# A change to a kernel

A Trainium2 kernel in Tile. Each change is traced through the code before it is run; then its result is given, and at the end why.

## The inputs

From the reference program:

~~~python
D_MODEL = 1024
BATCH = 1
SEQ = 2048
DEPTH = 1
DEC_BATCH = 1
DEC_SEQ = 64
PAST_LEN = 256
CHUNK = 64
N_PREV_CHUNKS = 8
BAND_PAST = N_PREV_CHUNKS * CHUNK
BAND_LEN = BAND_PAST + CHUNK
N_HEADS = 8
HEAD_DIM = 64
ATTN_DIM = N_HEADS * HEAD_DIM
CONV_DIM = D_MODEL // 2
CONV_K = 31
MAX_REL = 128
FFN_DIM = ((8 * D_MODEL + 3 * 256 - 1) // (3 * 256)) * 256
N_IN = 2 * CONV_DIM + 3 * ATTN_DIM + 2 * D_MODEL
ATTN_SCALE = 1.0 / math.sqrt(HEAD_DIM)
NORM_EPS = 1e-6
NEG_INF = -1e30
kernel_name = "streaming_conformer_conv_band_attn_hybrid"
_drawn_inputs = setup_inputs
def setup_inputs(seed: int = 0) -> dict:
    key = jax.random.key(seed)
    ks = iter(jax.random.split(key, 32))
    f32 = jnp.float32
    cache_len = min(BAND_PAST, PAST_LEN)
    def nrm(shape, scale):
        return jax.random.normal(next(ks), shape, f32) * scale
    return {
        "x_prompt": nrm((BATCH, SEQ, D_MODEL), 1.0),
        "x_sample": nrm((DEC_BATCH, DEC_SEQ, D_MODEL), 1.0),
        "c_prompt": nrm((BATCH, D_MODEL), 1.0),
        "c_sample": nrm((DEC_BATCH, D_MODEL), 1.0),
        "cache_conv": nrm((DEPTH, DEC_BATCH, CONV_K - 1, CONV_DIM), 1.0),
        "cache_k": nrm((DEPTH, DEC_BATCH, cache_len, N_HEADS, HEAD_DIM), 1.0),
        "cache_v": nrm((DEPTH, DEC_BATCH, cache_len, N_HEADS, HEAD_DIM), 1.0),
        "norm1_g": 1.0 + nrm((DEPTH, D_MODEL), 0.02),
        "norm2_g": 1.0 + nrm((DEPTH, D_MODEL), 0.02),
        "w_ada": nrm((DEPTH, D_MODEL, 6 * D_MODEL), 0.5 * D_MODEL ** -0.5),
        "b_ada": nrm((DEPTH, 6 * D_MODEL), 0.02),
        "w_in": nrm((DEPTH, D_MODEL, N_IN), D_MODEL ** -0.5),
        "w_dw": nrm((DEPTH, CONV_K, CONV_DIM), CONV_K ** -0.5),
        "b_dw": nrm((DEPTH, CONV_DIM), 0.02),
        "conv_ln_g": 1.0 + nrm((DEPTH, CONV_DIM), 0.02),
        "conv_ln_b": nrm((DEPTH, CONV_DIM), 0.02),
        "w_conv_out": nrm((DEPTH, CONV_DIM, D_MODEL), CONV_DIM ** -0.5),
        "q_norm_g": 1.0 + nrm((DEPTH, HEAD_DIM), 0.02),
        "k_norm_g": 1.0 + nrm((DEPTH, HEAD_DIM), 0.02),
        "rel_bias": nrm((DEPTH, N_HEADS, 2 * MAX_REL + 1), 0.5),
        "w_attn_out": nrm((DEPTH, ATTN_DIM, D_MODEL), ATTN_DIM ** -0.5),
        "w_o": nrm((DEPTH, D_MODEL, D_MODEL), D_MODEL ** -0.5),
        "w_ffn_in": nrm((DEPTH, D_MODEL, 2 * FFN_DIM), D_MODEL ** -0.5),
        "w_ffn_out": nrm((DEPTH, FFN_DIM, D_MODEL), FFN_DIM ** -0.5),
    }
def setup_inputs(seed=0):
    import zlib
    import numpy as np
    out = dict(_drawn_inputs(seed))
    spreads = {}
    factors = {'cache_k': 5.329,
     'cache_v': 4.323,
     'norm1_g': 2.721,
     'norm2_g': 8.0,
     'b_dw': 8.0,
     'conv_ln_g': 25.633,
     'conv_ln_b': 22.994,
     'q_norm_g': 8.0,
     'k_norm_g': 7.984,
     'rel_bias': 8.0}
    for name, (base, spread) in spreads.items():
        noise = np.random.default_rng([zlib.crc32(name.encode()), seed]).standard_normal(out[name].shape)
        drawn = base * np.exp(spread * noise) if base else spread * noise
        out[name] = __import__('jax').numpy.asarray(drawn.astype(out[name].dtype))
    for name, factor in factors.items():
        out[name] = (out[name] * factor).astype(out[name].dtype)
    return out
~~~

## The kernel

This version passes the check below. Parts that the changes do not touch are left out, as marked.

~~~python
from contextlib import ExitStack
import concourse.bass as bass
import concourse.tile as tile
from concourse import mybir
from concourse.masks import make_identity
from concourse._compat import with_exitstack
F32 = mybir.dt.float32
F32R = mybir.dt.float32r
AF = mybir.ActivationFunctionType
ALU = mybir.AluOpType
AX = mybir.AxisListType
PSUM = bass.MemoryType.PSUM
DRAM = bass.MemoryType.DRAM
P = 128
D = 1024
KT = 8
SEQ, SMP = 2048, 64
# ... lines 18 to 23 left out
NH, HD = 8, 64
FFN = 2816
# ... lines 26 to 28 left out
QB = 512
PBLOCKS = [(0, 576), (576, 1088), (1088, 1600), (1600, 2112)]
CBLOCKS = [(0, 704), (704, 1344), (1344, 2112)]
# ... lines 32 to 34 left out
ATTN = {"dve": 3000, "act": 4000}
ATTN_NS = 600.0
PL_LESS = 9e9
TT_LESS = 9e9
PE_LAG = 400.0
ON_ACT = (3,)
ON_POOL = ()
DMA_LAG = 4000.0
# ... lines 43 to 49 stand in the diff
TURN_NS = 600.0
KEPT = ("qkv", "in", "fi", "fo")
def token_tiles(lo, hi):
    head = [(0, SMP)] if lo == 0 else []
    return head + [(t, P) for t in range(max(lo, SMP), hi, P)]
def halves(lo, hi):
    n = hi - lo
    if n <= 512:
        return [(lo, hi)]
    mid = lo + n // 2
    return [(lo, mid), (mid, hi)]
def tile_chunks(lo, hi):
    t, n = token_tiles(lo, hi)[2]
    return [(lo, t + n), (t + n, hi)]
class Meter:
    def __init__(self, engine, name, stream):
        self.engine, self.name, self.stream = engine, name, stream
    def __getattr__(self, op):
# ... lines 68 to 70 left out
        def run(*args, **kw):
            out = kw.get("out", args[0] if args else None)
            n = 1
            for d in out.shape[1:]:
# ... lines 75 to 78 left out
class Lane:
    def __init__(self, room, spacing=0.0, wide=1, burst=1):
        self.gens, self.room, self.spacing, self.wide, self.burst = [], room, spacing, wide, burst
# ... lines 82 to 84 left out
    def start(self, gen):
        while len(self.gens) >= self.wide:
# ... lines 87 to 89 left out
    def step(self, entry):
        try:
            got = next(entry[0])
# ... lines 93 to 102 left out
    def pump(self, stream):
        for _ in range(self.burst):
# ... lines 105 to 107 left out
            entry = next((e for e in self.gens[: self.wide] if self.ready(e, stream)), None)
# ... lines 109 to 112 left out
    def drain(self, gens=None):
        while True:
            entry = next((e for e in self.gens if gens is None or e[0] in gens), None)
# ... lines 116 to 118 left out
class Stream:
# ... lines 120 to 122 left out
    def add(self, name, op, n, args, kw):
        if name == "pe":
# ... lines 125 to 127 left out
            elif x.dtype == F32:
                ns = max(n, 64) / (2.4 if "tile_position" in kw else 0.6)
            else:
                ns = (n if n >= 256 else 512) / 2.4
        elif name == "act":
            ns = 220 + 0.83 * n
        elif name == "pool":
# ... lines 135 to 141 left out
    def when(self, *names):
        return max(self.load[e] for e in names) + LAG
# ... lines 144 to 156 left out
    def at(self, t, f, aside=False):
        self.later.append((t, f, aside))
# ... lines 159 to 162 left out
class Weights:
    def __init__(self, engines, pool, dram, stream, keys, source, staging, held, kept):
        self.stream = stream
        self.sync, self.act, self.dve, self.gps = engines
        self.pool, self.dram, self.keys, self.source = pool, dram, keys, source
# ... lines 168 to 170 left out
        for i, key in enumerate(keys):
            n = times[key] = times.get(key, 0) + 1
            if key[0] != "mod" and (n == 1 or not kept(key)):
                self.rank[i] = len(self.raw)
                self.raw.append(i)
        self.again = {key for key, n in times.items() if n > 1 and kept(key)}
        self.loaded, self.n_loaded, self.ready, self.used, self.freed, self.given = {}, 0, [], 0, 0, 0
        self.fill()
        for _ in range(staging):
            self.load()
    def load(self):
        i = self.raw[self.n_loaded]
        key = self.keys[i]
        srcs, a, b = self.source(key)
        st = self.pool.tile([P, a, b], F32, tag="wst", name="wst", bufs=self.staging)
        for j, src in enumerate(srcs):
            self.sync.dma_start(st[:, j * a // len(srcs) : (j + 1) * a // len(srcs)], src)
        self.loaded[i] = st
        self.n_loaded += 1
    def split(self):
# ... lines 191 to 200 stand in the diff
        hi = self.pool.tile(shape, F32R, tag="whi", name="whi", bufs=self.held)
        lo = self.pool.tile(shape, F32R, tag="wlo", name="wlo", bufs=self.held)
        self.ready.append((hi, lo))
        if i not in self.rank:
            for t, d in zip((hi, lo), self.stored[key][0]):
                self.sync.dma_start(t.bitcast(F32), d)
            return
        st = self.loaded.pop(i)
        self.act.activation(hi, st, AF.Copy)
        e, name = (self.dve, "dve") if key[0] in ("in", "qkv") else (self.gps, "pool")
        self.stream.after(name, "act")
        e.tensor_tensor(lo, st, hi.bitcast(F32), ALU.subtract)
        def then(n=self.rank[i] + 1 + self.staging):
            if key in self.again and key not in self.stored:
                ds = [self.dram.tile(shape, F32, name="w_d" + "_".join(map(str, key)) + "_" + part) for part in "hl"]
                for t, d in zip((hi, lo), ds):
                    self.sync.dma_start(d, t.bitcast(F32))
                self.stored[key] = ds, shape
            self.load_to(n)
        self.stream.at(self.stream.when(name), then, True)
    def available(self):
        i = len(self.ready)
        return i < len(self.keys) and (
            i in self.loaded if i in self.rank else self.keys[i][0] == "mod" or self.keys[i] in self.stored
# ... lines 225 to 232 left out
    def get(self, key):
        assert self.keys[self.used] == key, (self.keys[self.used], key)
        self.used += 1
        while len(self.ready) < self.used:
            i = len(self.ready)
            if i in self.rank and i not in self.loaded:
                self.load_to(self.rank[i] + 1)
            else:
                self.free(self.freed + 1)
        return self.ready[self.used - 1]
    def done(self):
        self.given += 1
        self.stream.at(self.stream.when("pe"), lambda n=self.given: self.free(n), True)
    def free(self, n):
# ... lines 247 to 272 stand in the diff
            yield from (("wo", k) for k in range(KT))
        for f in range(0, NF + 2, 2):
            if f < NF:
                for e in (f, f + 1):
                    yield from (("fi", e * P), ("fi", FFN + e * P))
            if f:
                yield from (("fo", f - 2), ("fo", f - 1))
@with_exitstack
def streaming_layer(ctx: ExitStack, tc: tile.TileContext, I, O):
    nc = tc.nc
    stream = Stream()
    pe, dve, act, gps = (
        Meter(e, n, stream) for e, n in ((nc.tensor, "pe"), (nc.vector, "dve"), (nc.scalar, "act"), (nc.gpsimd, "pool"))
    )
    x_p, x_s = I["x_prompt"][0], I["x_sample"][0]
    w_in, w_ada = I["w_in"][0], I["w_ada"][0]
# ... lines 289 to 297 left out
    const = ctx.enter_context(tc.tile_pool(name="const", bufs=1))
    dram = ctx.enter_context(tc.tile_pool(name="dram", bufs=1, space=DRAM))
    wpool = ctx.enter_context(tc.tile_pool(name="wpool", bufs=1))
    q_d = dram.tile([2, NH // 2, P, T], F32, name="q_d")
    k_d = dram.tile([2, NH // 2, P, TK], F32, name="k_d")
    v_d = dram.tile([TK, NH, 2 * HD], F32, name="v_d")
    o_d = dram.tile([2, NH // 2, P, T], F32, name="o_d")
    c_d = dram.tile([2, 4, P, T], F32, name="c_d")
    g_d = dram.tile([2, KT, P, T], F32, name="g_d")
    x1_d = dram.tile([T, D], F32, name="x1_d")
    gt_d = dram.tile([2, 2, D], F32, name="gt_d")
    rb_d = dram.tile([NH, 768], F32, name="rb_d")
    sk_d = dram.tile([NH, P + 1, 768], F32, name="sk_d")
    ident = const.tile([P, P], F32, name="ident")
    make_identity(nc, ident)
# ... lines 313 to 318 left out
    A1 = const.tile([P, KT, 2], F32, name="A1")
    B1 = const.tile([P, KT, 2], F32, name="B1")
    A2 = const.tile([P, KT, 2], F32, name="A2")
    B2 = const.tile([P, KT, 2], F32, name="B2")
    cols = const.tile([P, 76], F32, name="cols")
    gates_c = const.tile([P, 2, 2, KT], F32, name="gates_c")
    lnh = const.tile([P, 8], F32, name="lnh")
    wd = const.tile([P, 4, TAPS], F32, name="wd")
    gqk = const.tile([P, 2], F32, name="gqk")
    gk = const.tile([P, HD], F32, name="gk")
    hist = const.tile([P, 4, HIST], F32, name="hist")
    hist_s = const.tile([P, 4, HIST], F32, name="hist_s")
    g1, g2 = cols[:, 0:8], cols[:, 8:16]
    bdw, lng, lnb = cols[:, 16:20], cols[:, 20:24], cols[:, 24:28]
    b_ada = cols[:, 28:76]
    def source(key):
# ... lines 335 to 345 stand in the diff
            return [by_col(w_fi, a)], KT, P
        if kind == "ca":
            return [by_col(w_co, a * P), by_col(w_ao, a * P)], KT, P
        return [(w_o if kind == "wo" else w_fo)[a * P : (a + 1) * P].unsqueeze(1)], 1, D
    def mm3(ps, lh, ll, rh, rl, first, last):
        pe.matmul(ps, lh, rh, start=first, stop=False)
        pe.matmul(ps, lh, rl, start=False, stop=False)
        pe.matmul(ps, ll, rh, start=False, stop=last)
        stream.spend()
    def split(hi, lo, src):
        act.activation(hi, src, AF.Copy)
        stream.after("dve", "act")
        dve.tensor_tensor(lo, src, hi.bitcast(F32), ALU.subtract)
    def either(n, less=0.0):
        d, p = (max(stream.load[e], stream.load["pe"]) for e in ("dve", "pool"))
        return (gps, "pool") if p + 60 + 2.25 * n + less < d + 75 + 1.04 * n else (dve, "dve")
    def low(hi, lo, src, n, less=0.0):
        e, name = either(n, less)
        stream.after(name, "act")
        e.tensor_tensor(lo, src, hi.bitcast(F32), ALU.subtract)
        return name
    def rsqrt_mean(pool, ssq, n, width, count):
        t = pool.tile([P, 8], F32, tag="rs_t", bufs=4)
        r = pool.tile([P, 8], F32, tag="rs_r", bufs=4)
        dve.tensor_scalar(t[:n, :width], ssq, 1.0 / count, EPS, ALU.mult, ALU.add)
        stream.after("pool", "dve")
        gps.tensor_tensor(r[:n, :width], t[:n, :width], mhalf[:n, :width], ALU.pow)
        return r[:n, :width]
    def to_columns(pool, tag, bufs, xn, n, place, A, B, which):
        for g in range(2):
            pt = ps_g.tile([P, 4, P], F32, tag="gp", name="pt")
            for k in range(4):
                kk = 4 * g + k
                pe.transpose(pt[:, k, :n], xn[:n, kk * P : (kk + 1) * P], ident[:n, :n])
            h = pool.tile([P, 4, P], F32, tag=tag, name="h32", bufs=bufs)
            for k in range(4):
                kk = 4 * g + k
                stream.after("dve", "pe")
                dve.tensor_scalar(
                    h[:, k, :n], pt[:, k, :n], A[:, kk, which : which + 1], B[:, kk, which : which + 1], ALU.mult, ALU.add
                )
            yield stream.when("dve")
            hi, lo = place(g)
# ... lines 389 to 391 left out
    ps_g = p1.enter_context(tc.tile_pool(name="ps_g", bufs=5, space=PSUM))
    ps_a = p1.enter_context(tc.tile_pool(name="ps_a", bufs=1, space=PSUM))
    wk = p1.enter_context(tc.tile_pool(name="wk", bufs=1))
    cl = wk.tile([P, KT, 32], F32, name="cl")
    sel = wk.tile([P, P], F32, name="sel")
    NT, NS = 7, 2
    def temp(name, shape=(P, 512)):
        return wk.tile(list(shape), F32, tag="t", name=name, bufs=NT)
    def parts(n=None, shape=(P, 512)):
        return (
            wk.tile(list(shape), F32R, tag="sh", name="part_h", bufs=NS),
            wk.tile(list(shape), F32R, tag="sl", name="part_l", bufs=NS),
        )
    def setup():
        r0 = temp("r0", (16, P))
        r1 = temp("r1", (76, P))
# ... lines 408 to 411 left out
        for name in ("norm1_g", "norm2_g", "b_dw", "conv_ln_g", "conv_ln_b", "b_ada"):
            a = by_row(I[name][0])
            nc.gpsimd.dma_start(r1[o : o + a.shape[0]], a)
            o += a.shape[0]
        pt = ps_g.tile([P, 512], F32, tag="gp", name="pt")
        pe.transpose(pt[:, :16], r0, ident[:16, :16])
        cc = wk.tile([P, 16], F32, tag="c0")
        dve.tensor_copy(cc, pt[:, :16])
        th = wk.tile([P, 16], F32, tag="th")
        act.activation(th, cc, AF.Tanh, scale=0.5)
        dve.scalar_tensor_tensor(th, th, 1.0, cc, ALU.add, ALU.mult)
        dve.tensor_scalar(cl[:, :, :2], th.rearrange("p (s k) -> p k s", s=2), 0.5, None, ALU.mult)
        W.fill()
# ... lines 425 to 436 stand in the diff
            for i in range(2):
                for j, g in enumerate((I["q_norm_g"], I["k_norm_g"])):
                    nc.sync.dma_start(gqk[HD * i : HD * i + HD, j : j + 1], g.rearrange("o d -> d o"))
            nc.sync.dma_start(gk, I["k_norm_g"].to_broadcast([P, HD]))
            cc = wk.tile([HIST, CONV], F32, tag="pr", name="cc", bufs=8)
            nc.sync.dma_start(cc, I["cache_conv"][0, 0])
            r2 = wk.tile([TAPS, CONV], F32, tag="pr", name="r2", bufs=8)
            nc.sync.dma_start(r2, I["w_dw"][0])
            yield
            pt = ps_a.tile([P, 4, P], F32, tag="o", name="pt")
            for c in range(4):
                pe.transpose(pt[:, c, :TAPS], r2[:, c * P : (c + 1) * P], ident[:TAPS, :TAPS])
                pe.transpose(pt[:, c, 64 : 64 + HIST], cc[:, c * P : (c + 1) * P], ident[:HIST, :HIST])
# ... lines 450 to 488 stand in the diff
        row = temp("row")
# ... lines 490 to 498 stand in the diff
            r = square(x_t, n)
# ... lines 500 to 507 stand in the diff
                o = pt[:, 0, t : t + n] if i < 4 else pt[:, 1, :n]
                pe.transpose(o, xs[i][:n, k * P : (k + 1) * P], ident[:n, :n])
            h = wk.tile([P, QB + SMP], F32, tag="pr", name="h32", bufs=8)
            for a, e, o, w in ((0, SMP, pt[:, 0, :SMP], 1), (SMP, 448, pt[:, 0, SMP:448], 0), (448, 576, pt[:, 1, :P], 0)):
                dve.tensor_scalar(h[:, a:e], o, A1[:, k, w : w + 1], B1[:, k, w : w + 1], ALU.mult, ALU.add)
            split(hh[:, k], hl[:, k], h)
# ... lines 514 to 522 stand in the diff
            t, n = tiles[i]
            if k // 2 not in ws:
                ws[k // 2] = W.get(("qkv", 0, k // 2))
            wh, wl = ws[k // 2]
            mm3(pss[i][:n], hh[:, k, t : t + n], hl[:, k, t : t + n], wh[:, k % 2], wl[:, k % 2], k == 0, k == KT - 1)
            if i == len(tiles) - 1 and k % 2:
                W.done()
        for k in range(KT - 2):
# ... lines 531 to 539 stand in the diff
        for i, (t, n) in enumerate(tiles):
            for k in (KT - 2, KT - 1):
                product(i, k)
            work.start(qk_rows(pss[i], n, gqk[:, 0:1], q_d, t, None))
        next(taps, None)
    def bias_rows():
        rv = wk.tile([NH, 257], F32, tag="bias", name="rv", bufs=1)
        rb = I["rel_bias"]
        nc.scalar.dma_start(rv, bass.AP(tensor=rb.tensor, offset=rb.offset + 256, ap=[[257, NH], [-1, 257]]))
        rr = wa.tile([NH, 768], F32, tag="x", name="rr", bufs=2)
        dve.memset(rr[:, :511], 0.0)
        dve.tensor_scalar(rr[:, :511], rr[:, :511], rv[:, 0:1], 8.0, ALU.add, ALU.mult)
        dve.tensor_scalar(rr[:, 511:], rv, 8.0, None, ALU.mult)
        nc.scalar.dma_start(rb_d, rr)
        skew = bass.AP(tensor=sk_d.tensor, offset=sk_d.offset, ap=[[(P + 1) * 768, NH], [769, P], [1, 768]])
        nc.scalar.dma_start(skew, rb_d.unsqueeze(1).to_broadcast([NH, P, 768]))
        far = temp("far")
# ... lines 557 to 562 left out
    def store_kq(src, n, dst, col, g=None):
        pt = ps_g.tile([P, 4, P], F32, tag="gp", name="pt")
        for hp in range(4):
            pe.transpose(pt[:, hp, :n], src[:n, hp * P : (hp + 1) * P], ident[:n, :n])
        stream.after("act", "pe")
        hi, lo = parts(shape=(P, 4, P))
        if g is None:
            split(hi[:, :, :n], lo[:, :, :n], pt[:, :, :n])
        else:
            act.activation(hi[:, :, :n], pt[:, :, :n], AF.Copy, scale=g)
            stream.after("dve", "act")
            dve.scalar_tensor_tensor(lo[:, :, :n], pt[:, :, :n], g, hi[:, :, :n].bitcast(F32), ALU.mult, ALU.subtract)
        def store():
            for j, t in enumerate((hi, lo)):
                nc.sync.dma_start(dst[j, :, :, col : col + n].rearrange("h p t -> p h t"), t[:, :, :n].bitcast(F32))
        stream.at(stream.when("act", "dve"), store)
    def store_v(src, n, row):
        vst = wa.tile([P, 4, 4, HD], F32R, tag="vst", name="vst", bufs=1)
        s = src[:n].rearrange("p (a c d) -> p a c d", a=4, c=2)
        stream.after("act", "pe")
        act.activation(vst[:n, :, 0:4:3], s, AF.Copy)
        stream.after("dve", "act")
        dve.tensor_tensor(vst[:n, :, 1:3], s, vst[:n, :, 0:4:3].bitcast(F32), ALU.subtract)
        stream.at(stream.when("act", "dve"), lambda: nc.sync.dma_start(
            v_d[row : row + n].rearrange("t h d -> t (h d)"), vst[:n].rearrange("p a c d -> p (a c d)").bitcast(F32)
        ))
    def qk_rows(ps, n, g, dst, col, out_rows):
        sq = temp("sq", (P, NH, HD))
        ssq = wk.tile([P, NH], F32, tag="ssq8", bufs=3)
        kn = wa.tile([P, NH, HD], F32, tag="kn", bufs=3)
        pv = ps[:n].rearrange("p (h d) -> p h d", h=NH)
# ... lines 594 to 597 left out
        dve.tensor_reduce(ssq[:n], sq[:n], AX.X, ALU.add)
# ... lines 599 to 601 left out
        e.tensor_tensor(kn[:n], kn[:n], r.unsqueeze(2).to_broadcast([n, NH, HD]), ALU.mult)
        t = stream.when(name)
        if out_rows is not None:
            ko = temp("ko", (P, NH, HD))
            e, name = either(512, TT_LESS)
            e.tensor_tensor(ko[:n], kn[:n], gk[:n].unsqueeze(1).to_broadcast([n, NH, HD]), ALU.mult)
            stream.at(stream.when(name), lambda: nc.sync.dma_start(out_rows, ko[:n].rearrange("p h d -> p (h d)")))
        yield t + PE_LAG
        store_kq(kn.rearrange("p h d -> p (h d)"), n, dst, col, g)
    def v_rows(ps, n, t):
        out = state_row(vs_p, vn_s, t, n)
        store_v(ps, n, kcol(t))
        if out is not None:
            v32 = temp("v32")
            act.activation(v32[:n], ps[:n], AF.Copy)
            stream.at(stream.when("act"), lambda: nc.sync.dma_start(out, v32[:n]))
    def cached_kv():
        rows_ = [(src, j) for j in range(CACHE // P) for src in (ck, cv)]
        ts = []
        for i, (src, j) in enumerate(rows_):
            for src_, j_ in rows_[len(ts) : i + 2]:
                t = temp("cache")
# ... lines 624 to 643 left out
    def load_mixed(c0, c1, i):
        src = half_columns("cin", i)
# ... lines 646 to 649 left out
    def load_x(t, n, pool, tag, bufs):
        x_t = pool.tile([P, D], F32, tag=tag, name="x_t", bufs=bufs)
        nc.sync.dma_start(x_t[:n], rows(x_p, x_s, t, n))
        return x_t
# ... lines 654 to 660 left out
    def norm_tile(lo, t, free):
# ... lines 662 to 668 left out
        for g in range(2):
            pt = ps_g.tile([P, 4, P], F32, tag="gp", name="pt")
# ... lines 671 to 674 left out
            for k in range(4):
                kk = 4 * g + k
# ... lines 677 to 683 left out
    def qkv(b, m, norms):
        lo, hi = PBLOCKS[b]
        tiles = token_tiles(lo, hi)
        ws = {}
# ... lines 688 to 695 left out
        for t, n in tiles:
            if t in norms:
                norm_lane.drain([norms[t]])
            ps = ps_g.tile([P, 512], F32, tag="gp", name="ps")
# ... lines 700 to 707 left out
    def columns(wh, wl, hh, hl, c0, c1):
        nk = len(wh)
        ps = ps_g.tile([P, 512], F32, tag="gp", name="ps")
        for k in range(nk):
            mm3(ps[:, : c1 - c0], wh[k], wl[k], hh[k][:, c0:c1], hl[k][:, c0:c1], k == 0, k == nk - 1)
        return ps
    def kts(t, a=0, b=KT):
        return [t[:, k] for k in range(a, b)]
    UW = HIST + QB + HIST + SMP
    YW = UW - HIST
    def glu(b, ct):
# ... lines 719 to 726 left out
        for c0, c1 in halves(0, hi - lo):
            pb = columns(kts(wb[0]), kts(wb[1]), kts(hh), kts(hl), c0, c1)
            tb = temp("tb")
            act.activation(tb[:, : c1 - c0], pb[:, : c1 - c0], AF.Tanh, scale=0.5)
            if c1 == hi - lo:
                W.done()
            pa = columns(kts(wa_[0]), kts(wa_[1]), kts(hh), kts(hl), c0, c1)
            cut = SMP if b == 0 else 0
            for s0, s1 in ((c0, min(c1, cut)), (max(c0, cut), c1)):
                if s0 < s1:
                    o = HIST + s0 + (HIST if b == 0 and s0 >= cut else 0)
                    dve.scalar_tensor_tensor(
                        u[:, o : o + s1 - s0], tb[:, s0 - c0 : s1 - c0], 1.0, pa[:, s0 - c0 : s1 - c0], ALU.add, ALU.mult
                    )
        W.done()
        return u
    def convolve(u, y, ct, b):
        w = UW if b == 0 else HIST + QB
        n = w - HIST
        states = [(cs_s, HIST + SMP)] if b == 0 else [(cs_p, w)] if b == len(PBLOCKS) - 1 else []
        for rows_, e in states:
            pt = ps_g.tile([P, 512], F32, tag="gp", name="pt")
            pe.transpose(pt[:HIST, :P], u[:, e - HIST : e], ident)
            s = wa.tile([HIST, P], F32, tag="cc", name="cc", bufs=2)
            dve.tensor_scalar(s, pt[:HIST, :P], 0.5, None, ALU.mult)
            stream.at(stream.when("dve"), lambda s=s, rows_=rows_: nc.sync.dma_start(rows_[:, ct * P : (ct + 1) * P], s))
            yield
        gps.tensor_copy(hist[:, ct], u[:, w - HIST : w])
        dve.tensor_scalar(y[:, ct, :n], u[:, :n], wd[:, ct, 0:1], bdw[:, ct : ct + 1], ALU.mult, ALU.add)
        for k in range(1, TAPS):
            dve.scalar_tensor_tensor(y[:, ct, :n], u[:, k : k + n], wd[:, ct, k : k + 1], y[:, ct, :n], ALU.mult, ALU.add)
            yield
    def conv_norm(y, c0, n, t0):
        yv = y[:, :, c0 : c0 + n]
        yield lambda: not conv.gens
        s = wk.tile([P, 512], F32, tag="ln_s", bufs=1)
        def total():
            ps = ps_g.tile([P, 512], F32, tag="gp", name="pm")
            pe.matmul(ps[:, :n], ones, s[:, :n], start=True, stop=True)
            return ps
        gps.tensor_tensor(s[:, :n], yv[:, 0], yv[:, 1], ALU.add)
        for ct in (2, 3):
            gps.tensor_tensor(s[:, :n], s[:, :n], yv[:, ct], ALU.add)
# ... lines 770 to 772 left out
        for ct in range(4):
# ... lines 774 to 776 left out
        for ct in range(1, 4):
            tmp = temp("ln")
            act.activation(tmp[:, :n], yv[:, ct], AF.Square)
            yield stream.when("act")
            gps.tensor_tensor(s[:, :n], s[:, :n], tmp[:, :n], ALU.add)
# ... lines 782 to 784 left out
        act.activation(s[:, :n], pm[:, :n], AF.Sqrt, bias=eps_t)
# ... lines 786 to 791 left out
        done = []
        for ct in range(4):
            gps.tensor_tensor(yv[:, ct], yv[:, ct], s[:, :n], ALU.mult)
            done.append(stream.when("pool"))
        for ct in range(4):
            yield done[ct]
            tmp = temp("ln")
            act.activation(tmp[:, :n], yv[:, ct], AF.Tanh, bias=lnh[:, 4 + ct : 5 + ct], scale=lnh[:, ct : ct + 1])
            yield stream.when("act")
            dve.tensor_scalar(yv[:, ct], yv[:, ct], lng[:, ct : ct + 1], lnb[:, ct : ct + 1], ALU.mult, ALU.add)
            dve.scalar_tensor_tensor(tmp[:, :n], tmp[:, :n], 1.0, yv[:, ct], ALU.add, ALU.mult)
            yield stream.when("dve")
            hi, lo = parts()
            act.activation(hi[:, :n], tmp[:, :n], AF.Copy)
            yield stream.when("act")
            name = low(hi[:, :n], lo[:, :n], tmp[:, :n], n, TT_LESS)
            def store(ct=ct, hi=hi, lo=lo):
                for l, a in enumerate((hi, lo)):
                    nc.sync.dma_start(c_d[l, ct, :, t0 : t0 + n], a[:, :n].bitcast(F32))
            stream.at(stream.when(name), store)
    def gates(b, free):
# ... lines 813 to 835 stand in the diff
        pr = wk.tile([P, 640], F32, tag="pr", name="pr", bufs=8)
        sm = wk.tile([P, 4], F32, tag="sm", name="sm", bufs=9)
        nb = ps.shape[1]
        stream.after("dve", "pe")
        dve.tensor_tensor_reduce(
            out=pr[:n, :w].rearrange("p (a b) -> p a b", a=nb), in0=ps, in1=bias.rearrange("p (a b) -> p a b", a=nb),
            scale=0.125, scalar=-3e38, op0=ALU.add, op1=ALU.max, accum_out=sm[:n, 0:1],
        )
        dve.tensor_scalar(sm[:n, 1:2], sm[:n, 0:1], -1.0, None, ALU.mult)
        free = stream.when("dve")
        stream.after("act", "dve")
        act.activation(pr[:n, :w], pr[:n, :w], AF.Exp, bias=sm[:n, 1:2], accum_out=sm[:n, 2:3])
        return pr, sm, free, stream.when("act")
    def softmax_scale(pr, sm, n, w, on_act):
# ... lines 850 to 853 left out
        else:
            dve.tensor_scalar(pr[:n, :w], pr[:n, :w], sm[:n, 3:4], None, ALU.mult)
    def load_qk(h, q0, nq, k0, nk):
        hp, i = divmod(h, 2)
        r = slice(HD * i, HD * i + HD)
        q2 = wk.tile([P, 2, QB], F32R, tag="q2", name="q2", bufs=1)
        kk = wk.tile([P, 1024], F32R, tag="kk", name="kk", bufs=1)
        for d in range(2):
            nc.sync.dma_start(q2[HD * d : HD * d + HD, :, :nq].bitcast(F32), q_d[:, hp, r, q0 : q0 + nq].rearrange("l d t -> d l t"))
            nc.sync.dma_start(kk[HD * d : HD * d + HD, :nk].bitcast(F32), k_d[d, hp, r, k0 : k0 + nk])
        return q2, kk
# ... lines 865 to 872 left out
    def finish_head(h, po, n, q0, key):
        i = h % 2
        if i == 0:
            o_tiles[key] = wk.tile([P, QB if key == "p" else SMP], F32, tag="o32_" + key, name="o32_" + key, bufs=1)
        o32 = o_tiles[key]
        mine, other = slice(HD * i, HD * i + HD), slice(HD * (1 - i), HD * (1 - i) + HD)
        t = temp("other")
# ... lines 880 to 882 left out
        if i:
# ... lines 884 to 886 left out
            def store():
                for l, a in enumerate((hi, lo)):
                    nc.sync.dma_start(o_d[l, h // 2, :, q0 : q0 + n], a[:, :n].bitcast(F32))
            stream.at(stream.when("dve"), store)
# ... lines 891 to 895 left out
    def load_bias(h):
        bias = wk.tile([P, 640], F32, tag="bias", name="bias", bufs=1)
        nc.sync.dma_start(bias, sk_d[h, :P, P - 1 : P - 1 + 640])
        return bias
    order, loaded, now = [], {}, {"scored": -1, "finished": -1, "bias": None}
# ... lines 901 to 905 left out
    def fetch(i):
        if i < len(order) and i not in loaded:
            x, h = order[i]
            now["qk", i] = load_qk(h, *spans(x))
            if now["bias"] is None or now["bias"][0] != h:
                now["bias"] = h, load_bias(h)
# ... lines 912 to 916 left out
    def attend(i):
# ... lines 918 to 923 left out
        (q2, kk), (_, bias), vnow = now["qk", i], now["bias"], now["v", i]
        fetch_v(i + 1)
        tiles = []
        for t in range(0, nq, P):
            n = min(P, nq - t)
            ps = ps_a.tile([P, 2, 512], F32, tag="s", name="sc")
            if x not in (0, "s"):
                for j in range(2):
                    for d in range(2):
                        pe.matmul(ps[:, j, :320], q2[:, d, t : t + P], kk[:, t + 320 * j : t + 320 * j + 320], start=d == 0, stop=d == 1)
                w, src, bs = 640, ps[:, :, :320], bias
            else:
                w = nk if x == "s" else t + P
                for d in range(2):
                    pe.matmul(ps[:n, 0, :w], q2[:, d, t : t + n], kk[:, :w], start=d == 0, stop=d == 1)
                src, bs = ps[:n, 0:1, :w], bias[:n, 256:576] if x == "s" else bias[:, 640 - w :]
            pr, sm, free, ready = softmax_max(src, n, w, bs)
            tiles.append((pr, sm, n, w))
# ... lines 942 to 946 left out
            if t:
                softmax_scale(*tiles[-2], x in ON_ACT)
        yield ready
        softmax_scale(*tiles[-1], x in ON_ACT)
# ... lines 951 to 954 left out
        if x == "s":
            pt = ps_g.tile([P, 512], F32, tag="gp", name="ptp")
# ... lines 957 to 959 left out
            for j, m in js:
                c = slice(j * SMP, j * SMP + SMP)
                pe.transpose(pt[:m, c], tiles[0][0][:SMP, j * P : j * P + m], ident[:SMP, :SMP])
# ... lines 963 to 966 left out
            for j, m in js:
                c = slice(j * SMP, j * SMP + SMP)
                for y_ in (ph, pl):
                    pe.matmul(po[:, :SMP], vnow[:m, j], y_[:m, c], start=j == 0 and y_ is ph, stop=j == 2 and y_ is pl)
        else:
            seq = (0, 1, 2, 3) if x == 0 else (3, 4, 0, 1, 2)
            def av(jj, ph, pl, _):
# ... lines 974 to 984 left out
            for jj in seq:
# ... lines 986 to 988 left out
                pt = ps_g.tile([P, 512], F32, tag="gp", name="ptp")
                t0 = 0 if x else jj
                for t in range(t0, 4):
                    j = (jj - t + (5 if t > jj else 0)) if x else jj
                    pe.transpose(pt[:, t * P : t * P + P], tiles[t][0][:, j * P : j * P + P], ident)
# ... lines 994 to 997 left out
                if x in ON_POOL and jj % 2:
                    p32 = temp("p32")
# ... lines 1000 to 1002 left out
                    gps.tensor_tensor(pl[:, t0 * P :], p32[:, :w], ph[:, t0 * P :].bitcast(F32), ALU.subtract)
                    pend.append((jj, ph, pl, stream.when("pool")))
                else:
                    split(ph[:, t0 * P :], pl[:, t0 * P :], pt[:, t0 * P :])
                    pend.append((jj, ph, pl, stream.when("dve")))
                yield
            for args in pend:
                yield args[3] + PE_LAG
                av(*args)
# ... lines 1012 to 1018 stand in the diff
    stream.lanes = [norm_lane, work, attn, tail, conv]
    hh = wk.tile([P, KT, QB + SMP], F32R, tag="hh", name="hh")
# ... lines 1021 to 1027 stand in the diff
    for b, stage in ORDER:
        lo, hi = PBLOCKS[b]
        if stage == "q":
            free, ahead = {"columns": 0}, {}
            if b + 1 < len(PBLOCKS):
                ahead = {t: norm_tile(hi, t, free) for t, _ in token_tiles(*PBLOCKS[b + 1])}
        if stage == "q" and b == 0:
            pass
        elif stage in ("q", "k", "v"):
            qkv(b, "qkv".index(stage), norms)
            if stage == "v":
# ... lines 1039 to 1044 left out
                stream.at(stream.load["pe"] + HEADS_NS, heads)
        elif stage == "g":
            for g in gates(b, free):
# ... lines 1048 to 1050 left out
                if g == SIDE_G and b == len(PBLOCKS) - 1:
# ... lines 1052 to 1056 left out
                    src = load_mixed(*tile_chunks(*CBLOCKS[0])[0], 0)
            norms = ahead
        else:
            if b == 0 and stage == 1:
                bias_rows()
            if stage == 0:
# ... lines 1063 to 1065 left out
            conv.add(convolve(glu(b, stage), y, stage, b))
            if stage == 3:
# ... lines 1068 to 1072 left out
        for _ in range(MODS.get((b, stage), 0)):
            next(mods)
    next(mods)
# ... lines 1076 to 1081 left out
    ps_g = ctx.enter_context(tc.tile_pool(name="ps_c", bufs=8, space=PSUM))
    wk = ctx.enter_context(tc.tile_pool(name="wk2", bufs=1))
    work = Lane({}, 600.0)
    turns = Lane({}, TURN_NS, wide=2)
    stream.lanes = [turns, work]
# ... lines 1087 to 1089 left out
    def gt_row(w, which):
        t = wk.tile([P, D], F32, tag=f"gt{which}", name=f"gt{which}")
        nc.sync.dma_start(t, gt_d[w, which : which + 1].to_broadcast([P, D]))
        return t
    def gate_columns(c0, c1, ct=None):
        if ct is None:
            return [gate_columns(c0, c1, 0), gate_columns(c0, c1, 1)]
        g = [wk.tile([P, CW // 2], F32, tag="tg", name="tg", bufs=4) for _ in range(2)]
        for j in range(2):
            nc.sync.dma_start(g[j][:, : c1 - c0], g_d[j, ct, :, c0:c1])
        return g
    def merge(lo, c0, c1, src, mh, ml, ahead):
        n = c1 - c0
        for ct in range(KT):
            g = ahead.pop(0)
            wh, wl = W.get(("ca", ct))
            m = []
            for j in range(2):
                ps = columns(
                    kts(wh, 4 * j, 4 * j + 4), kts(wl, 4 * j, 4 * j + 4), kts(src[0][j], 0, 4), kts(src[1][j], 0, 4), 0, n
                )
                t = wk.tile([P, CW // 2], F32, tag="t1", name="t1", bufs=4)
                dve.scalar_tensor_tensor(t[:, :n], g[j][:, :n], 1.0, ps[:, :n], ALU.add, ALU.mult)
# ... lines 1113 to 1119 left out
        which = int(t < SMP)
        if which not in gt1:
# ... lines 1122 to 1143 left out
    c0, c1 = tile_chunks(*CBLOCKS[0])
    nxt = gate_columns(*c0)
    srcs = [src, load_mixed(*c1, 1)]
    for s, (lo, hi) in enumerate(CBLOCKS):
        tiles = token_tiles(lo, hi)
# ... lines 1149 to 1152 left out
        for (c0, c1), src in zip(tile_chunks(lo, hi), srcs):
# ... lines 1154 to 1158 left out
            pss = [[ps_g.tile([P, 512], F32, tag="gp", name="pw") for _ in range(2)] for _ in grp]
# ... lines 1160 to 1166 left out
            ws = {}
# ... lines 1168 to 1190 left out
        def up_part(f, f0, wg, wu, i):
            c0, c1 = chunks[i]
# ... lines 1193 to 1202 left out
        def up(f0):
            if f0 == 0:
                ws = [(W.get(("fi", f * P)), W.get(("fi", FFN + f * P))) for f in (0, 1)]
# ... lines 1206 to 1219 left out
        def down(f0s):
            last = f0s[-1] == NF - 2
            fs = [f for f0 in f0s for f in (f0, f0 + 1)]
            ws = [W.get(("fo", f)) for f in fs]
            for i, (t, n) in enumerate(tiles):
                c = slice(t - lo, t - lo + n)
                for j in range(2):
                    f = slice(512 * j, 512 * j + 512)
                    ps = ps_g.tile([P, 512], F32, tag="gp", name="pd")
# ... lines 1229 to 1244 left out
        def fold():
            for which in {int(t < SMP) for t, _ in tiles}:
                gt2[which] = gt_row(1, which)
            xs = {}
            def load(i):
                t, n = tiles[i]
                xs[i] = wk.tile([P, D], F32, tag="x", name="x_t", bufs=3)
# ... lines 1252 to 1269 left out
        if s + 1 < len(CBLOCKS):
            nxt = gate_columns(*tile_chunks(*CBLOCKS[s + 1])[0])
            srcs = [load_mixed(*c, i) for i, c in enumerate(tile_chunks(*CBLOCKS[s + 1]))]
# ... lines 1273 to 1298 left out
~~~

## The check

Each version is built for the chip and then run in the instruction-level simulator with its race detector on. The run must end, and the outputs must be finite and agree with the reference within bounds. A version can fail by a data race, a semaphore race, a deadlock, NaN or inf, wrong values, a read of memory that it has not written, or a refusal by the build. The simulator fills memory that was never written with NaN and refuses most reads of bytes that still belong to an earlier tile. Tile gives a tile its slot at its first write; tiles of one tag take their slots in the order in which the code first writes them, while other ready work may be reordered; a deadlock over slots is found when the kernel is built.

## Change 1, to the kernel above

~~~diff
--- before.py
+++ after.py
@@ -43,7 +43,7 @@
 CACHE_LAG = 16000.0
 HEADS_NS = 2000.0
 SIDE_G = 10
-SPLIT_G = 3
+SPLIT_G = 2
 NORM_G = 11
 NORM_W = 2
 SCORE_ROOM = {"dve": 2500}
@@ -191,10 +191,9 @@
         i = len(self.ready)
         key = self.keys[i]
         if key[0] == "mod":
-            srcs, a, b = self.source(key)
+            (src,), a, b = self.source(key)
             w = self.pool.tile([P, a, b], F32, tag="whi", name="wmod", bufs=self.held)
-            for j, src in enumerate(srcs):
-                self.sync.dma_start(w[:, :, j * P : (j + 1) * P], src)
+            self.sync.dma_start(w, src)
             self.ready.append((w, None))
             return
         shape = list(self.loaded[i].shape) if i in self.rank else self.stored[key][1]
@@ -247,26 +246,26 @@
         if self.freed < n:
             self.freed = n
             self.fill()
-MOD_CHUNKS = ((0, 1), (3, 4), (2, 5))
-MODS = {(b, ct): 2 for b in (0, 1) for ct in range(4)}
+MOD_HALVES = [(c6, half) for c6 in (3, 4, 2, 5) for half in range(2)]
+MODS = {(b, ct): 1 for b in (1, 2) for ct in range(4)}
 ORDER = [(b, st) for b in range(4) for st in ("q", 0, "k", 1, "v", 2, 3, "g")]
 def weight_order():
-    mods = iter([("mod", g, ct, h) for g in (1, 2) for ct in range(KT) for h in range(2)])
+    mods = iter([("mod", *half, i) for half in MOD_HALVES for i in range(4)])
     for ct in range(KT + 2):
-        if ct < KT:
-            yield from (("mod", 0, ct, h) for h in range(2))
+        if ct < KT and ct % 2 == 0:
+            yield from (("mod", c6, ct // 2, h, 0) for c6 in (0, 1) for h in range(2))
         if ct >= 2 and ct % 2 == 0:
             yield ("qkv", 0, ct // 2 - 1)
     for b, stage in ORDER:
         if stage == "g":
-            for g in range(16):
-                yield ("in", 2560 + g * P)
+            for g in range(0, 16, 2):
+                yield from (("in", 2560 + g * P, h) for h in range(2))
         elif stage in ("q", "k", "v"):
             if b or stage != "q":
                 yield from (("qkv", "qkv".index(stage), k) for k in range(4))
         else:
             yield from (("in", CONV + stage * P), ("in", stage * P))
-        yield from (next(mods) for _ in range(2 * MODS.get((b, stage), 0)))
+        yield from (next(mods) for _ in range(4 * MODS.get((b, stage), 0)))
     for lo, hi in CBLOCKS:
         for _ in range(2):
             yield from (("ca", c) for c in range(KT))
@@ -335,11 +334,16 @@
         kind, a = key[0], key[1]
         by_col = lambda w, c0, n=P: w[:, c0 : c0 + n].rearrange("(k p) n -> p k n", p=P)
         if kind == "mod":
-            r = slice(512 * key[3], 512 * key[3] + 512)
-            return [by_col(w_ada[r], c6 * D + key[2] * P) for c6 in MOD_CHUNKS[a]], 4, 2 * P
+            if len(key) == 5:
+                r = slice(512 * key[3], 512 * key[3] + 512)
+                return [by_col(w_ada[r], a * D + key[2] * 2 * P, 2 * P)], 4, 2 * P
+            r = slice(256 * key[3], 256 * key[3] + 256)
+            return [by_col(w_ada[r], a * D + key[2] * 512, 512)], 2, 512
         if kind == "qkv":
             r = slice(2 * key[2] * P, 2 * key[2] * P + 2 * P)
             return [by_col(w_in[r], 2 * CONV + 512 * a, 512)], 2, 512
+        if kind == "in" and len(key) == 3:
+            return [by_col(w_in[512 * key[2] : 512 * key[2] + 512], a, 2 * P)], 4, 2 * P
         if kind == "in":
             return [by_col(w_in, a)], KT, P
         if kind == "fi":
@@ -425,12 +429,18 @@
         dve.memset(cl[:, :, 2:], 0.0)
         dve.memset(sel, 0.0)
         dve.tensor_reduce(sel[:, :2], ident.rearrange("p (j s) -> p s j", j=4)[:, :2], AX.X, ALU.add)
+        for h in range(2):
+            dve.tensor_reduce(
+                sel[:, 2 + 2 * h : 4 + 2 * h], ident.rearrange("p (k h s) -> p h s k", k=2, h=2)[:, h, :2], AX.X, ALU.add
+            )
         def vectors():
             pt = ps_g.tile([P, 512], F32, tag="gp", name="pt")
             pe.transpose(pt[:, :76], r1, ident[:76, :76])
             dve.tensor_copy(cols, pt[:, :76])
             for c6 in (1, 4):
                 dve.tensor_scalar(b_ada[:, 8 * c6 : 8 * c6 + 8], b_ada[:, 8 * c6 : 8 * c6 + 8], 1.0, None, ALU.add)
+            for c6, f in ((2, 0.25), (5, 0.5)):
+                dve.tensor_scalar(b_ada[:, 8 * c6 : 8 * c6 + 8], b_ada[:, 8 * c6 : 8 * c6 + 8], f, None, ALU.mult)
             dve.tensor_scalar(lnh, cols[:, 20:28], 0.5, None, ALU.mult)
             dve.memset(hist, 0.0)
         def taps():
@@ -450,39 +460,53 @@
             dve.tensor_scalar(wd, pt[:, :, :TAPS], 0.5, None, ALU.mult)
             dve.tensor_scalar(hist_s, pt[:, :, 64 : 64 + HIST], 2.0, None, ALU.mult)
         return vectors, taps
-    def mod_rows(pa, g, ct):
-        for half in range(2):
-            w, _ = W.get(("mod", g, ct, half))
+    def mod_sums(pa, keys):
+        for i, key in enumerate(keys):
+            w, _ = W.get(key)
+            a, b = w.shape[1:]
             for j in range(4):
+                k, c = divmod(j * 2 * P, b)
                 pe.matmul(
-                    pa[32 * j : 32 * j + 32, : 2 * P], cl[:, 4 * half + j], w[:, j], start=half == 0, stop=half == 1,
-                    tile_position=(0, 32 * j),
+                    pa[32 * j : 32 * j + 32], cl[:, a * i + k], w[:, k, c : c + 2 * P], start=i == 0,
+                    stop=i == len(keys) - 1, tile_position=(0, 32 * j),
                 )
             W.done()
-        R = temp("R", (P, 2 * P))
+    def mod_rows(pa):
+        R = temp("R", pa.shape)
         stream.after("dve", "pe")
-        dve.tensor_copy(R, pa[:, : 2 * P])
+        dve.tensor_copy(R, pa)
         return R
-    def mod_columns(pa, R, g, ct):
-        pc = pa[:, 2 * P :].rearrange("p (c s) -> p c s", c=2)
-        for c in range(2):
-            pe.matmul(pc[:, c], R[:, c * P : c * P + P], sel, start=True, stop=True)
+    def mod_columns(pc, R, c6, ct, nh):
+        pc = pc.rearrange("p (e n) -> p e n", e=2)
+        for e in range(2):
+            pe.matmul(pc[:, e], R[:, e * P : e * P + P], sel, start=True, stop=True)
         stream.after("dve", "pe")
-        b0, b1 = (b_ada[:, 8 * c6 + ct : 8 * c6 + ct + 1] for c6 in MOD_CHUNKS[g])
-        if g == 2:
-            dve.tensor_scalar(gates_c[:, 0, :, ct], pc[:, 0, :2], b0, 0.25, ALU.add, ALU.mult)
-            dve.tensor_scalar(gates_c[:, 1, :, ct], pc[:, 1, :2], b1, 0.5, ALU.add, ALU.mult)
+        pc = pc[:, :, 2 * (nh - 1) : 2 * (2 * nh - 1)].rearrange("p e (h s) -> p e h s", h=nh)
+        cs = slice(ct, ct + 2 * nh)
+        def place(a):
+            return a[:, cs].rearrange("p (h e) s -> p e h s", e=2)
+        def wide(a):
+            return a.rearrange("p (h e) -> p e h", e=2).unsqueeze(3).to_broadcast([P, 2, nh, 2])
+        bias = wide(b_ada[:, 8 * c6 + ct : 8 * c6 + ct + 2 * nh])
+        if c6 in (2, 5):
+            i = (2, 5).index(c6)
+            dve.scalar_tensor_tensor(
+                place(gates_c[:, i].rearrange("p s k -> p k s")), pc, (0.25, 0.5)[i], bias, ALU.mult, ALU.add
+            )
             return
-        A, B, gain = ((A1, B1, g1), (A2, B2, g2))[g]
-        dve.tensor_scalar(B[:, ct], pc[:, 0, :2], b0, None, ALU.add)
-        dve.tensor_scalar(A[:, ct], pc[:, 1, :2], b1, gain[:, ct : ct + 1], ALU.add, ALU.mult)
+        out = place({0: B1, 1: A1, 3: B2, 4: A2}[c6])
+        dve.tensor_tensor(out, pc, bias, ALU.add)
+        if c6 in (1, 4):
+            dve.tensor_tensor(out, out, wide({1: g1, 4: g2}[c6][:, cs]), ALU.mult)
     def mod_steps():
-        for g in (1, 2):
-            for ct in range(KT):
-                pa = ps_g.tile([P, 512], F32, tag="gp", name="pa")
-                R = mod_rows(pa, g, ct)
-                stream.at(stream.when("dve"), lambda pa=pa, R=R, g=g, ct=ct: mod_columns(pa, R, g, ct))
-                yield
+        for c6, half in MOD_HALVES:
+            pa = ps_g.tile([P, 512], F32, tag="gp", name="pa")
+            mod_sums(pa[:, : 2 * P], [("mod", c6, half, i) for i in range(4)])
+            R = mod_rows(pa[:, : 2 * P])
+            stream.at(
+                stream.when("dve"), lambda pa=pa, R=R, c6=c6, half=half: mod_columns(pa[:, 2 * P :], R, c6, 4 * half, 2)
+            )
+            yield
         stream.flush()
         pt = ps_g.tile([P, 512], F32, tag="gp", name="pt")
         pe.transpose(pt[:32, :P], gates_c.rearrange("p c s k -> p (c s k)"), ident)
@@ -490,9 +514,11 @@
         dve.tensor_copy(row[:32, :P], pt[:32, :P])
         nc.sync.dma_start(gt_d.rearrange("c s (k n) -> (c s k) n", n=P), row[:32, :P])
         yield
-    def first_block():
+    def first_rows():
+        places = ((wa, "x", 2), (wa, "x", 2), (wa, "vst", 1), (wk, "kk", 1), (wk, "q2", 1))
+        return [load_x(*tl, *place) for tl, place in zip(token_tiles(*PBLOCKS[0]), places)]
+    def first_block(xs):
         tiles = token_tiles(*PBLOCKS[0])
-        xs = [load_x(*tl, *place) for tl, place in zip(tiles, ((wa, "x", 2), (wa, "x", 2), (wa, "vst", 1), (wk, "kk", 1), (wk, "q2", 1)))]
         vectors, taps = setup()
         taps = taps()
         for x_t, (t, n) in zip(xs, tiles):
@@ -500,8 +526,14 @@
             dve.tensor_scalar(x_t[:n], x_t[:n], r, None, ALU.mult)
         def modulation(ct):
             pa = ps_a.tile([P, 512], F32, tag="o", name="pa")
-            R = mod_rows(pa, 0, ct)
-            return lambda: mod_columns(pa, R, 0, ct)
+            cs = [slice(c6 * 2 * P, (c6 + 1) * 2 * P) for c6 in range(2)]
+            for c6, c in enumerate(cs):
+                mod_sums(pa[:, c], [("mod", c6, ct // 2, h, 0) for h in range(2)])
+            R = mod_rows(pa)
+            def rest():
+                for c6, c in enumerate(cs):
+                    mod_columns(pa[:, c], R[:, c], c6, ct, 1)
+            return rest
         def turn(k):
             pt = ps_a.tile([P, 2, 512], F32, tag="s", name="pt")
             for i, (t, n) in enumerate(tiles):
@@ -514,9 +546,7 @@
         rest = modulation(0)
         vectors()
         rest()
-        rest = modulation(1)
         turn(0)
-        rest()
         pss = [ps_g.tile([P, 512], F32, tag="gp", name="ps") for _ in tiles]
         ws = {}
         def product(i, k):
@@ -531,9 +561,10 @@
             if k == 2:
                 next(taps)
             turn(k + 1)
-            rest = modulation(k + 2)
+            if k % 2 == 0:
+                rest = modulation(k + 2)
             for i in range(len(tiles)):
-                if i == 2:
+                if i == 2 and k % 2 == 0:
                     rest()
                 product(i, k)
         turn(KT - 1)
@@ -813,23 +844,29 @@
         o = PBLOCKS[b][0]
         w = PBLOCKS[b][1] - o
         def part(g, ws, c0, c1):
-            ps = columns(kts(ws[0]), kts(ws[1]), kts(hh), kts(hl), c0, c1)
+            ps = columns(*ws, kts(hh), kts(hl), c0, c1)
             t = temp("gate")
             stream.after("act", "pe")
             act.activation(t[:, : c1 - c0], ps[:, : c1 - c0], AF.Tanh, scale=0.5)
             stream.at(stream.when("act"), lambda: nc.sync.dma_start(g_d[g // 8, g % 8, :, o + c0 : o + c1], t[:, : c1 - c0]))
+        def pair(g):
+            ws = [W.get(("in", 2560 + g * P, h)) for h in range(2)]
+            return [[[w[l][:, k, e * P : e * P + P] for w in ws for k in range(4)] for l in range(2)] for e in range(2)]
         n = 16 - SPLIT_G if b + 1 < len(PBLOCKS) else 16
-        for g in range(n):
-            ws = W.get(("in", 2560 + g * P))
-            for c in halves(0, w):
-                part(g, ws, *c)
-            W.done()
-            yield g
-        rest = {g: W.get(("in", 2560 + g * P)) for g in range(n, 16)}
+        for g in range(0, n, 2):
+            for e, ws in enumerate(pair(g)):
+                for c in halves(0, w):
+                    part(g + e, ws, *c)
+                if e:
+                    W.done()
+                    W.done()
+                yield g + e
+        rest = [ws for g in range(n, 16, 2) for ws in pair(g)]
         for c0, c1 in ((0, w // 2), (w // 2, w)):
-            for g in rest:
-                part(g, rest[g], c0, c1)
-                if c1 == w:
+            for i, ws in enumerate(rest):
+                part(n + i, ws, c0, c1)
+                if c1 == w and i % 2:
+                    W.done()
                     W.done()
             free["columns"] = c1
     def softmax_max(ps, n, w, bias):
@@ -1012,7 +1049,6 @@
         yield stream.when("pe")
         yield from finish_head(h, po, SMP if x == "s" else QB, q0, "s" if x == "s" else "p")
         now["finished"] = i
-    W = Weights((nc.sync, act, dve, gps), wpool, dram, stream, list(weight_order()), source, 3, 5, lambda key: key[0] in KEPT)
     norm_lane, work = Lane({}, wide=NORM_W), Lane({}, wide=3)
     attn = Lane(ATTN, ATTN_NS, wide=2)
     conv, tail = Lane({"dve": CONV_ROOM}, burst=4), Lane({})
@@ -1021,7 +1057,9 @@
     hl = wk.tile([P, KT, QB + SMP], F32R, tag="hl", name="hl")
     side = ExitStack()
     wa = side.enter_context(tc.tile_pool(name="wa", bufs=1, side="right"))
-    first_block()
+    xs = first_rows()
+    W = Weights((nc.sync, act, dve, gps), wpool, dram, stream, list(weight_order()), source, 3, 5, lambda key: key[0] in KEPT)
+    first_block(xs)
     norm_lane.add(cached_kv())
     mods = mod_steps()
     norms = {}
~~~

### Trace

1. Hunks in order.
 - `SPLIT_G` goes from 3 to 2.
 - The "mod" branch of `Weights.split` makes one DMA into a `whi` tile.
 - `MOD_HALVES`, `MODS` and `weight_order` get new keys and a new order.
 - `source` gets three key shapes.
 - `setup` adds `sel` columns 2 to 5 and scales `b_ada` for c6 2 and 5.
 - `mod_sums`, `mod_rows`, `mod_columns` and `mod_steps` are rewritten (`pa` banks, `R` on tag `t`).
 - `first_rows` is split from `first_block`, and `modulation` covers two chunks.
 - `gates` works on pairs.
 - `W` is constructed later.

2. Key order in the first block. The generator gives four `("mod", c6, 0, h, 0)`, then at ct=2 four mods of index 1 and `("qkv",0,0)`, at ct=4 mods 2 and qkv 1, at ct=6 mods 3 and qkv 2, and at ct=8 qkv 3. The code calls `modulation(0)`, then k=0 calls `modulation(2)` and `product(.,0)`. k=1 reuses `ws[0]`, k=2 calls `modulation(4)` and gets qkv 1, k=4 calls `modulation(6)` and gets qkv 2, and the tail gets qkv 3. Inside a modulation the order is c6 outer, h inner, the same as the generator. The assertion in `get` holds.

3. Key order later. `MODS` has 8 stages of one step, and `4 * MODS` draws 32 keys. `MOD_HALVES` has 8 entries of four keys, also 32, so `next(mods)` in the generator never runs dry. Eight `next(mods)` calls leave `mod_steps` at its eighth yield, and the one after `ORDER` flushes and stores `gt_d`. Each step's four keys come after that stage's `in` keys, as the `for _ in range(MODS.get(...))` loop does. It matches.

4. Shapes. `len(key) == 5` gives rows 512h, 256 columns, [128,4,256]. The four-element key gives rows 256i, 512 columns, [128,2,512]. Both are 4 KiB per partition, like the old mod tile. `(src,), a, b` unpacks a one-element list in each mod case.

5. Sums. With b=256, `divmod(j*256,256)` is (j,0), so `cl[:, 4i+j]` meets row tile 4i+j. With b=512, j=0..3 gives (0,0),(0,256),(1,0),(1,256), and `cl[:, 2i+k]` meets row tile 2i+k, at most 7. Group j=2k+h then holds column half h.
 Does `sel` agree? `"p (k h s) -> p h s k"` with k=2, h=2 has s=32, so column 2+2h+s is 1 on partitions 64k+32h+s, which are groups h and h+2. Columns 0 and 1 sum all four groups. It agrees, and the memset precedes the reductions on those bytes.

6. PSUM accumulation. In `modulation` two sums share one bank: columns 0:256 for c6=0, 256:512 for c6=1. Would the second `start` spoil the first? The Trainium skill's page on PSUM says that a first matmul clears the bits of the whole bank in the quadrants it writes, not the data. The c6=0 group has both of its h passes issued before c6=1 starts, so nothing remains to accumulate. Each j writes its own quadrant. For the eight later halves, i=0 starts in each quadrant and i=1..3 add; no other group opens between. The column matmuls come after `R` has copied the bank, and Tile orders that write after the read.
 All 128 rows of `pa` are written, since `cl` has 32 columns with 2 onward cleared by `dve.memset(cl[:, :, 2:], 0.0)`.

7. `mod_columns`, nh=1: the slice is `0:2`, giving [P,2,1,2]. nh=2: `2:6`, giving [P,2,2,2] as e,h,s. The column within the 512 is 256h+128e+m, so the chunk is 4·half+2h+e. `place` splits `(h e)` the same way, as does `wide`. B is pc+b; A is (pc+b)·gain, with 1 already in b for c6 1 and 4. For gates, f·pc + f·b equals the old (pc+b)·f, with b scaled in `vectors()`, which is issued before any gate step. Values agree.

8. Operand legality. Each instruction has at most one PSUM input, `pc`; bias is SBUF. All start at partition 0, so no quadrant mismatch arises. `tensor_tensor` has three free dimensions, as `store_v` already uses with `s` of [n,4,2,64].
 `scalar_tensor_tensor` for gates also has three: output steps 1,2,8, which do not merge. Is that encodable with an immediate? The Trainium skill says the three-pattern tensor-tensor layout is 3-D and has no immediate; it does not give the scalar-tensor-tensor layout. Printed uses of that op, such as `store_kq`, reach two free dimensions. This stays open as the least supported line.

9. Readiness in `first_block`. `turn(1)` at k=0 needs chunk 1, which `modulation(0)` wrote through its `rest()`. `turn(2)` at k=1 needs chunk 2, written by `rest()` at k=0, i==2. `turn(3)` at k=2 uses the same pair. Chunks 4 and 5 come at k=2, first needed at k=3; chunks 6 and 7 at k=4, first needed at k=5 and after the loop. Five tiles exist, so i==2 always occurs.
 `ps_a` tag `o` has one slot: `taps` takes it at the head of k=2 at the earliest inside the loop, when the k=0 `rest` is already issued and `modulation(4)` has not begun. No cycle.

10. Gates. `pair(g)` builds for each e two lists of eight [P,128] slices, row tile 4h+k, which `columns` takes with nk=8. The source for `("in", c, h)` has rows 512h and 256 columns, so e=1 is column block g+1. With n=14 the pairs are g=0..12, and `rest` comes from `pair(14)`: two entries, i=0 and 1. Done is called twice per pair, after its last use. On the last block n=16, and `rest` is empty. Yields still pass 10 and 11. The 3-tuples differ from the 2-tuple `in` keys, and their stored DRAM names differ. At most two tiles are held of five slots, so forced frees in `get` touch only tiles already done.

11. Moved construction. `first_rows` touches `wa` and `wk` only; `W` exists before `first_block`, whose `setup` calls `W.fill()`. The five places serve five tiles. No SBUF growth appears.

12. Delayed `mod_columns`. `pa` holds one of five `gp` slots until the queued lambda runs. There was a burst of two such tiles per stage; now there is one. The scheduling body of `Stream` is left out, but the printed pressure falls.

13. Forecast: the arithmetic, key order, slots and PSUM groups close. The riskiest new access is the three-dimensional `scalar_tensor_tensor` into `gates_c`. Its values close by `place` and `wide` sharing `(h e)`; only its encoding is unproved, so a refusal by the build is the leading alternative. A pass is expected.

Verdict before the run: it passes the check (chance of passing: 77 in 100).

### Result

The version was refused by the build.

~~~text
AssertionError: scalar_tensor_tensor: in1 lowers to [[76, 128], [1, 2], [2, 2], [0, 2]], which has 3 free dimensions of more than one element; the compiler back end takes at most two besides the partition dimension (contiguous dimensions merge: slice or rearrange the operand so that they do, or issue one scalar_tensor_tensor per outer index) (the compiler back end: "ScalarTensorTensor instruction requires 2D or 3D inputs")
  line 154, in tick: e[1]()
  line 507, in <lambda>: stream.when("dve"), lambda pa=pa, R=R, c6=c6, half=half: mod_columns(pa[:, 2 * P :], R, c6, 4 * half, 2)
  line 493, in mod_columns: dve.scalar_tensor_tensor(
  line 77, in run: return f(*args, **kw)
~~~

## Trying a fix

Step 8 left this line open, and the message settles it: `in1` is `wide(...)` of `b_ada`, whose e, h and s steps 1, 2 and 0 cannot merge, nor can the output's 1, 2 and 8. A repair must hand `scalar_tensor_tensor` two free dimensions; one instruction per e does so.

~~~diff
--- before.py
+++ after.py
@@ -491,7 +491,7 @@
         if c6 in (2, 5):
             i = (2, 5).index(c6)
-            dve.scalar_tensor_tensor(
-                place(gates_c[:, i].rearrange("p s k -> p k s")), pc, (0.25, 0.5)[i], bias, ALU.mult, ALU.add
-            )
+            out = place(gates_c[:, i].rearrange("p s k -> p k s"))
+            for e in range(2):
+                dve.scalar_tensor_tensor(out[:, e], pc[:, e], (0.25, 0.5)[i], bias[:, e], ALU.mult, ALU.add)
             return
         out = place({0: B1, 1: A1, 3: B2, 4: A2}[c6])
~~~

For each e the output keeps steps 2 and 8, the bias 2 and 0, and `pc` merges into one run of four, so all three operands fit. Both instructions together write the same sixteen-column share with the same values, and no tile is added. The three-dimensional `tensor_tensor` forms for c6 3 and 4 were built before this line was reached. What remains is a slot deadlock or a race in the unbuilt last block, hidden by the refusal; a pass is likelier. Chance of passing: 86 in 100.

The patched version passed the check.

The run confirms that the build takes both instructions and that the whole check passes; the patched version was not run on a chip. The patch cures the fault for the check and gives up one merged instruction per gate step. "A repair must" is too strong: `tensor_tensor` already took three free dimensions. "sixteen-column share" is wrong: the pair writes eight columns. "unbuilt last block" leaves out the rest of block 2 and the `CBLOCKS` part.

## Why change 1 failed

The deciding rule comes from the message: `scalar_tensor_tensor` takes at most two free dimensions besides the partition dimension, after contiguous ones merge. Before the change the gate branch used one `tensor_scalar` per chunk, on `pc[:, 0, :2]` or `pc[:, 1, :2]`, a single free dimension. The steps for c6 = 3 and 4, which come first, passed the builder with `tensor_tensor` on the same shapes.

On a chip. The build refuses this version, so no program exists and nothing reaches a chip.

The trace in hindsight. Step 8 found the line, counted three free dimensions and left it open. Step 13 then forecast a pass, with a refusal by the build as the leading alternative. That forecast was the deciding false step.

The printed code gave a warning: the printed calls of that op, such as those in `glu`, `convolve` and `store_kq`, use at most two free dimensions after the partition. That is a hint, not proof; the limit of two is stated only by the message. Step 8 looked at the output's steps and did not work out `bias`, the operand the assertion names. Its precedent for `tensor_tensor` is also misplaced: `s` in `store_v` is contiguous and merges, and the operand there with three free dimensions is `vst[:n, :, 0:4:3]`.

Step 10's count of two tiles held of five slots is to be read per tag: `W.get` hands out a `whi` and a `wlo` per key, so a pair holds two slots of each tag. Step 9 has a slip: the `next(taps)` at k = 2 runs only the loads before the `yield`, and the transposes that take tag `o` come at `next(taps, None)` after the last products, when every `rest` has been issued. Its conclusion stands, and the patched version passed with these parts unchanged. Step 6 says that `R` has copied the bank. That holds in `modulation`; in `mod_steps` `R` copies only the 256 columns of sums, and the column matmuls write the other 256. The sums are complete and copied by then, so that conclusion stands too.

To carry over. When a change adds a `scalar_tensor_tensor` or reshapes its operands, write each operand as step and count pairs, merge what is contiguous, and count the free dimensions of more than one element: the builder takes at most two, a broadcast of step 0 included, although it took three for `tensor_tensor`.
